# A change to a kernel

A Trainium2 kernel in Tile for eight cores. Each change is traced through the code before it is run; then its result is given, and at the end why.

## The inputs

From the reference program:

~~~python
D_MODEL = 1024
BATCH = 1
SEQ = 4096
DEPTH = 1
MIX_WIDTH = D_MODEL
CONV_WIDTH = MIX_WIDTH // 2
ATTN_HEADS = 8
HEAD_DIM = (MIX_WIDTH - CONV_WIDTH) // ATTN_HEADS
ATTN_WIDTH = ATTN_HEADS * HEAD_DIM
CONV_K = 3
DILATED_CONFIGS = ((128, 1), (512, 4), (2048, 16))
Q_BLOCK = 128
NUM_BUCKETS = 32
MAX_DISTANCE = 1024
EPS = 1e-6
NEG = -1e30
kernel_name = "hybrid_shortconv_dilated_attn_block"
_drawn_inputs = setup_float32
def setup_float32(seed: int = 0) -> dict:
    key = jax.random.key(0)
    ks = jax.random.split(key, 9)
    proj_cols = 4 * CONV_WIDTH + 4 * ATTN_WIDTH
    x = jax.random.normal(ks[0], (BATCH, SEQ, D_MODEL), jnp.float32)
    norm_w = 1.0 + 0.05 * jax.random.normal(ks[1], (D_MODEL,), jnp.float32)
    w_in = jax.random.normal(ks[2], (D_MODEL, proj_cols), jnp.float32) * D_MODEL ** -0.5
    conv_w = jax.random.normal(ks[3], (CONV_K, CONV_WIDTH), jnp.float32) * CONV_K ** -0.5
    conv_b = 0.01 * jax.random.normal(ks[4], (CONV_WIDTH,), jnp.float32)
    q_norm_w = 1.0 + 0.05 * jax.random.normal(ks[5], (HEAD_DIM,), jnp.float32)
    k_norm_w = 1.0 + 0.05 * jax.random.normal(ks[6], (HEAD_DIM,), jnp.float32)
    rel_bias = 0.5 * jax.random.normal(ks[7], (NUM_BUCKETS, ATTN_HEADS), jnp.float32)
    w_out = jax.random.normal(ks[8], (MIX_WIDTH, D_MODEL), jnp.float32) * MIX_WIDTH ** -0.5
    return {"x": x, "norm_w": norm_w, "w_in": w_in, "conv_w": conv_w, "conv_b": conv_b,
            "q_norm_w": q_norm_w, "k_norm_w": k_norm_w, "rel_bias": rel_bias, "w_out": w_out}
def setup_float32(seed=0):
    import zlib
    import numpy as np
    out = dict(_drawn_inputs(seed))
    spreads = {}
    factors = {'conv_b': 8.0, 'q_norm_w': 8.0, 'k_norm_w': 8.0, 'rel_bias': 3.227}
    for name, (base, spread) in spreads.items():
        noise = np.random.default_rng([zlib.crc32(name.encode()), seed]).standard_normal(out[name].shape)
        drawn = base * np.exp(spread * noise) if base else spread * noise
        out[name] = __import__('jax').numpy.asarray(drawn.astype(out[name].dtype))
    for name, factor in factors.items():
        out[name] = (out[name] * factor).astype(out[name].dtype)
    return out
def setup_inputs():
    return {k: jnp.asarray(v).astype(jnp.bfloat16) for k, v in setup_float32(0).items()}
~~~

## The kernel

This version passes the check below.

~~~python
import contextlib
import math
import numpy as np
import concourse.bass as bass
from concourse import mybir
F32 = mybir.dt.float32
F16 = mybir.dt.float16
BF16 = mybir.dt.bfloat16
ACT = mybir.ActivationFunctionType
ALU = mybir.AluOpType
ALL = [list(range(8))]
NEG = -1e30
EPS = 1e-6
DIL = (1, 4, 16)
def input_shard_spec():
    return {}
def _bucket(rel):
    n = np.abs(rel)
    nf = np.maximum(n, 1).astype(np.float32)
    large = 8 + (np.log(nf / np.float32(8)) / np.float32(math.log(128.0)) * np.float32(8)).astype(np.int32)
    large = np.minimum(large, 15)
    return np.where(rel > 0, 16, 0) + np.where(n < 8, n, large)
def _consts():
    onehot = np.zeros((33, 3, 512), np.float32)
    for g, d in enumerate(DIL):
        for i in range(512):
            rel = i - 255
            if abs(rel) <= 64:
                onehot[int(_bucket(np.array(rel * d))), g, i] = 1.0
            else:
                onehot[32, g, i] = NEG
    p = np.arange(128)
    sel = np.zeros((128, 40, 128), np.float32)
    s = 0
    for d in (4, 16):
        w = 128 // d
        for r in range(d):
            sel[:, s, :] = (p[None, :] % d == r) & (p[None, :] // d == p[:, None] % w)
            s += 1
    for d in (4, 16):
        w = 128 // d
        for t in range(d):
            sel[:, s, :] = (p[None, :] // w == t) & (p[None, :] % w == p[:, None] // d)
            s += 1
    msk = np.zeros((128, 40), np.float32)
    msk[:, 0:4] = p[:, None] // 32 == np.arange(4)[None]
    msk[:, 4:20] = p[:, None] // 8 == np.arange(16)[None]
    msk[:, 20:24] = p[:, None] % 4 == np.arange(4)[None]
    msk[:, 24:40] = p[:, None] % 16 == np.arange(16)[None]
    blk = np.kron(np.eye(2), np.ones((64, 64))) / 64.0
    return onehot, sel, msk, blk
def kernel(tc, ins, outs):
    nc = tc.nc
    import ml_dtypes
    from concourse.libnrt import PhysicalAddress, get_dma_mask_from_physical, logical_to_physical_core_id
    bf = ml_dtypes.bfloat16
    xf = ins["x"].rearrange("b s d -> (b s) d")
    outf = outs[0].rearrange("b s d -> (b s) d")
    onehot_np, sel_np, msk_np, blk_np = _consts()
    hm_np = np.ones((8, 8, 1), np.float32)
    hm_np[0, 0] = 0.0
    hm_np[7, 7] = 0.0
    blob_np = np.concatenate([np.eye(128), blk_np, msk_np], axis=1)
    c_blob = nc.inline_tensor(blob_np.astype(bf), name="c_blob")
    c_onehot = nc.inline_tensor(onehot_np.astype(bf).reshape(33, 1536), name="c_onehot")
    c_sel = nc.inline_tensor(sel_np.astype(bf).reshape(128, 40 * 128), name="c_sel")
    c_hm = nc.inline_tensor(hm_np, name="c_hm")
    bline = nc.dram_tensor("bline", [3, 128 * 512 + 512], BF16)
    vdram = nc.dram_tensor("vdram", [4096, 64], F16)
    KB = 1024
    ET = mybir.EngineType
    pid = nc.partition_id()
    first = pid == 0
    nc.scalar.preload_act_table_set("natural_log_exp_and_others")
    with (
        tc.sbuf_pool(name="const", bufs=1) as cp,
        tc.sbuf_pool(name="ovl", bufs=1) as op,
        tc.sbuf_pool(name="work", bufs=2) as wp,
        tc.psum_pool(name="ps", bufs=4) as pp,
        contextlib.ExitStack() as stack,
    ):
        stack.enter_context(tc.manual_schedule(engines={ET.PE, ET.Activation, ET.DVE, ET.Pool, ET.SP}))
        nwB = op.tile([128, 1024], BF16, name="nwB", offset=110 * KB)
        xs = cp.tile([128, 4, 1024], BF16, name="xs")
        for j in range(4):
            nc.sync.dma_start(out=xs[:, j, :], in_=xf[bass.ds(pid * 128 + 1024 * j, 128), :])
            if j == 1:
                nc.sync.dma_start(out=nwB[:], in_=ins["norm_w"].rearrange("(o c) -> o c", o=1).to_broadcast((128, 1024)))
        zero = cp.tile([128, 512], BF16, name="zero")
        nc.vector.memset(zero[:], 0.0)
        epsb = cp.tile([128, 1], F32, name="epsb")
        nc.vector.memset(epsb[:], EPS)
        blob = cp.tile([128, 296], BF16, name="blob")
        nc.scalar.dma_start(out=blob[:], in_=c_blob[:, :])
        blk, msk = blob[:, 128:256], blob[:, 256:296]
        rb = cp.tile([33, 1], BF16, name="rb")
        nc.vector.memset(rb[:], 1.0)
        nc.gpsimd.dma_start(out=rb[0:32, :], in_=ins["rel_bias"][:, bass.ds(pid, 1)], allow_slow_non_contiguous=True)
        small = cp.tile([128, 2], BF16, name="small")
        nc.gpsimd.dma_start(out=small[0:64, 0:1], in_=ins["q_norm_w"].rearrange("(c o) -> c o", o=1))
        nc.gpsimd.dma_start(out=small[64:128, 0:1], in_=ins["k_norm_w"].rearrange("(c o) -> c o", o=1))
        onehot = op.tile([33, 3, 512], BF16, name="onehot", offset=104 * KB)
        nc.gpsimd.dma_start(out=onehot[:], in_=c_onehot.rearrange("k (g w) -> k g w", g=3))
        ident = cp.tile([128, 128], F16, name="ident")
        nc.vector.tensor_copy(out=ident[:], in_=blob[:, 0:128])
        wsrc = ins["w_in"].rearrange("(k p) c -> p k c", p=128)
        wsec = {}
        def load_sec(name, sec, off):
            wsec[name] = op.tile([128, 8, 512], BF16, name="w" + name, offset=off)
            nc.sync.dma_start(out=wsec[name][:], in_=wsrc[:, :, 512 * sec : 512 * sec + 512])
        load_sec("v", 6, 16 * KB)
        wqk = op.tile([128, 8, 2, 512], BF16, name="wqk", offset=0)
        for hh in range(2):
            for s in range(2):
                c0 = 2048 + 512 * s + 256 * hh
                nc.sync.dma_start(out=wqk[:, :, s, 256 * hh : 256 * hh + 256], in_=wsrc[:, :, c0 : c0 + 256])
        xh = cp.tile([8, 1024], BF16, name="xh")
        nc.sync.dma_start(out=xh[0:1, :], in_=xf[bass.ds((pid * 128 + 4095) & 4095, 1), :])
        nc.sync.dma_start(out=xh[1:4, :], in_=xf[1023 : 1023 + 3072, :].rearrange("(j r) d -> j r d", j=3)[:, bass.ds(pid * 128, 1), :])
        nc.sync.dma_start(out=xh[4:7, :], in_=xf[128 : 128 + 3072, :].rearrange("(j r) d -> j r d", j=3)[:, bass.ds(pid * 128, 1), :])
        nc.sync.dma_start(out=xh[7:8, :], in_=xf[bass.ds((pid * 128 + 3200) & 4095, 1), :])
        hm = cp.tile([8, 1], F32, name="hm")
        nc.sync.dma_start(out=hm[:], in_=c_hm[bass.ds(pid, 1), :, :].rearrange("o r c -> (o r) c"))
        cwr = cp.tile([16, 128], BF16, name="cwr")
        nc.sync.dma_start(out=cwr[0:12, :], in_=ins["conv_w"].rearrange("t (b c) -> (t b) c", c=128))
        nc.sync.dma_start(out=cwr[12:16, :], in_=ins["conv_b"].rearrange("(b c) -> b c", c=128))
        load_sec("za", 7, 24 * KB)
        load_sec("zc", 3, 32 * KB)
        load_sec("gb", 1, 40 * KB)
        load_sec("u", 0, 48 * KB)
        load_sec("gc", 2, 56 * KB)
        sel = cp.tile([128, 40, 128], BF16, name="sel")
        woc = cp.tile([128, 4, 1024], BF16, name="woc")
        warm = pp.tile([128, 512], F32, name="O", bufs=2)
        def dummies(n):
            for i in range(n):
                nc.tensor.matmul(warm[:], zero[:, 0:128], zero[:], start=True, stop=True, skip_group_check=True)
        dummies(14)
        hT = op.tile([128, 8, 4, 128], F16, name="hT", offset=96 * KB)
        hTh = cp.tile([128, 8, 8], F16, name="hTh")
        vs = op.tile([128, 8, 4, 64], F16, name="vs", offset=72 * KB)
        def norm_scale(src, n):
            ss = wp.tile([128, 1], F32, name="ss", bufs=4)
            junk = wp.tile([128, 1024], BF16, name="junk", bufs=1)
            nc.scalar.activation(out=junk[0:n, :], in_=src, func=ACT.Square, accum_out=ss[0:n, :])
            lg = wp.tile([128, 1], F32, name="lg", bufs=4)
            nc.scalar.activation(out=lg[0:n, :], in_=ss[0:n, :], func=ACT.Ln, scale=1.0 / 1024, bias=epsb[0:n, :])
            rs = wp.tile([128, 1], F32, name="rs", bufs=4)
            nc.scalar.activation(out=rs[0:n, :], in_=lg[0:n, :], func=ACT.Exp, scale=-0.5)
            return rs
        def norm_mul(src, rs, n):
            hn = wp.tile([128, 1024], F16, name="hn", bufs=2)
            nc.vector.scalar_tensor_tensor(out=hn[0:n, :], in0=src, scalar=rs[0:n, :], in1=nwB[0:n, :], op0=ALU.mult, op1=ALU.mult)
            return hn
        def v_proj(j):
            ps = pp.tile([128, 512], F32, name="mm", bufs=2)
            for k in range(8):
                nc.tensor.matmul(ps[:], hT[:, k, j, :], wsec["v"][:, k, :], start=(k == 0), stop=(k == 7))
            nc.scalar.copy(out=vs[:, :, j, :], in_=ps[:].rearrange("p (h e) -> p h e", h=8))
        rss = [norm_scale(xs[:, j, :], 128) for j in range(4)]
        for j in range(4):
            hn = norm_mul(xs[:, j, :], rss[j], 128)
            pt = pp.tile([128, 8, 128], F16, name="s")
            for k in range(8):
                nc.tensor.transpose(pt[:, k, :], hn[:, 128 * k : 128 * k + 128], ident[:])
            if j % 2:
                nc.scalar.copy(out=hT[:, :, j, :], in_=pt[:])
            else:
                nc.vector.tensor_copy(out=hT[:, :, j, :], in_=pt[:])
            if j:
                v_proj(j - 1)
            else:
                dummies(4)
        nrm = cp.tile([128, 1], F32, name="nrm")
        nc.vector.tensor_copy(out=nrm[:], in_=small[:, 0:1])
        nc.vector.tensor_scalar(out=nrm[0:64, :], in0=nrm[0:64, :], scalar1=0.125, scalar2=None, op0=ALU.mult)
        v_proj(3)
        with tc.collective(replica_groups=ALL, shared_outs=[vdram[:, :]], sems=1, stream="v") as cc:
            inc = cc.remote_dma_broadcast_einops(
                vdram.rearrange("(j r t) e -> t r j e", j=4, r=8), vs[:], remote_sem=cc.sems[0], rearrange="R t S j e -> S t R j e")
            cc.wait_inc(cc.sems[0], inc, acquire=[vdram[:, :]])
        qks = op.tile([128, 4, 8, 128], F16, name="qks", offset=64 * KB)
        lhsb = cp.tile([33, 128], BF16, name="lhsb")
        bl = op.tile([128, 3, 512], BF16, name="bl", offset=107 * KB)
        tab = cp.tile([128, 3, 384], BF16, name="tab")
        cw = cp.tile([128, 16], F32, name="cw")
        def qk_proj(h):
            ps = pp.tile([128, 512], F32, name="mm", bufs=2) if h % 2 else pp.tile([128, 512], F32, name="s")
            for k in range(8):
                for s in range(2):
                    nc.tensor.matmul(ps[64 * s : 64 * s + 64, :], wqk[:, k, s, 64 * h : 64 * h + 64], hT[:, k, :, :],
                                     start=(k == 0), stop=(k == 7))
            sq = wp.tile([128, 512], BF16, name="sq")
            nc.scalar.activation(out=sq[:], in_=ps[:], func=ACT.Square)
            return ps, sq
        def qk_norm(h, ps, sq):
            pn = pp.tile([128, 512], F32, name="O", bufs=2)
            nc.tensor.matmul(pn[:], blk, sq[:], start=True, stop=True)
            lg = wp.tile([128, 512], F32, name="f5", bufs=4)
            nc.scalar.activation(out=lg[:], in_=pn[:], func=ACT.Ln, bias=epsb[:])
            rs = wp.tile([128, 512], F32, name="f5", bufs=4)
            nc.scalar.activation(out=rs[:], in_=lg[:], func=ACT.Exp, scale=-0.5)
            nc.vector.scalar_tensor_tensor(out=qks[:, :, h, :], in0=ps[:].rearrange("p (j t) -> p j t", j=4), scalar=nrm[:],
                                           in1=rs[:].rearrange("p (j t) -> p j t", j=4),
                                           op0=ALU.mult, op1=ALU.mult)
        def bias_line(g):
            if g == 0:
                nc.vector.tensor_copy(out=lhsb[:], in_=rb[:].to_broadcast((33, 128)))
            pb = pp.tile([128, 512], F32, name="s")
            nc.tensor.matmul(pb[:], lhsb[:], onehot[:, g, :], start=True, stop=True)
            nc.vector.tensor_copy(out=bl[:, g, :], in_=pb[:])
        prev = None
        for h in range(8):
            cur = qk_proj(h)
            if prev:
                qk_norm(h - 1, *prev)
            prev = cur
            if h < 3:
                bias_line(h)
            elif h == 3:
                nc.sync.dma_start(out=bline[:, 0 : 128 * 512].rearrange("g (q w) -> q g w", w=512), in_=bl[:])
                rsh = norm_scale(xh[:], 8)
                nc.vector.tensor_tensor(out=rsh[0:8, :], in0=rsh[0:8, :], in1=hm[:], op=ALU.mult)
                hnh = norm_mul(xh[:], rsh, 8)
            elif h == 5:
                pt = pp.tile([128, 8, 8], F16, name="s")
                for k in range(8):
                    nc.tensor.transpose(pt[:, k, :], hnh[0:8, 128 * k : 128 * k + 128], ident[0:8, 0:8])
                nc.vector.tensor_copy(out=hTh[:], in_=pt[:])
            elif h == 6:
                nc.sync.dma_start(out=tab[:], in_=bline[:, 127 : 127 + 128 * 511].rearrange("g (q w) -> q g w", w=511)[:, :, 0:384])
                nc.sync.dma_start(out=sel[:], in_=c_sel.rearrange("p (s q) -> p s q", s=40))
                nc.sync.dma_start(out=woc[:], in_=ins["w_out"][0:512, :].rearrange("(b p) n -> p b n", p=128))
                pw = pp.tile([128, 16], F32, name="s")
                nc.tensor.matmul(pw[:], cwr[:], ident[0:16, 0:16], start=True, stop=True)
                nc.vector.tensor_scalar(out=cw[:], in0=pw[:], scalar1=0.5, scalar2=None, op0=ALU.mult)
        NT = {0: 32, 1: 8, 2: 2}
        def tiles_of(half):
            return {
                0: [(0, 0, 16 * half + t) for t in range(16)],
                1: [(1, r, 4 * half + t) for r in range(4) for t in range(4)],
                2: [(2, r, half) for r in range(16)],
            }
        def start_of(g, pi):
            return min(max(2 * pi - 1, 0), 2 * NT[g] - 4)
        asil = cp.tile([128, 8, 2, 128], BF16, name="asil")
        pc = cp.tile([128, 4, 4, 130], BF16, name="pc")
        yc = cp.tile([128, 4, 512], BF16, name="yc")
        v4s = "p (j t) -> p j t"
        us = {}
        dg = cp.tile([128, 12, 128], BF16, name="dg")
        def posts(name, cb, ps):
            if name in ("za", "zc"):
                th = wp.tile([128, 512], F32, name="f5", bufs=4)
                out = asil[:, 2 * cb : 2 * cb + 2, :, :].rearrange("p h f t -> p (h f t)") if name == "za" else yc[:, cb, :]
                return [(1, lambda: nc.scalar.activation(out=th[:], in_=ps[:], func=ACT.Tanh, scale=0.5)),
                        (6, lambda: nc.vector.scalar_tensor_tensor(out=out, in0=th[:], scalar=1.0, in1=ps[:], op0=ALU.add, op1=ALU.mult))]
            if name == "gb":
                return [(2, lambda: nc.vector.tensor_tensor(out=yc[:, cb, :], in0=ps[:], in1=yc[:, cb, :], op=ALU.mult))]
            if name == "u":
                us[cb] = wp.tile([128, 512], F32, name="f5", bufs=4)
                return [(2, lambda: nc.vector.tensor_copy(out=us[cb][:], in_=ps[:]))]
            if name == "gc":
                return [(2, lambda: nc.vector.tensor_tensor(out=pc[:, cb, :, 1:129], in0=ps[:].rearrange(v4s, j=4),
                                                            in1=us[cb][:].rearrange(v4s, j=4), op=ALU.mult))]
            return [(2, lambda: nc.vector.scalar_tensor_tensor(out=yc[:, cb, :], in0=ps[:], scalar=cw[:, 12 + cb : 13 + cb], in1=yc[:, cb, :],
                                                               op0=ALU.add, op1=ALU.mult))]
        cnt = [0]
        def projections(items):
            late = []
            def tick():
                for e in late:
                    e[0] -= 1
                for e in [e for e in late if e[0] <= 0]:
                    late.remove(e)
                    e[1]()
            for name, cb in items:
                if name == "halo":
                    ph = pp.tile([128, 2, 4, 2, 4], F32, name="O", bufs=2)
                    for s, nm_ in enumerate(("u", "gc")):
                        for c in range(4):
                            for k in range(8):
                                nc.tensor.matmul(ph[:, s, c, :, :], wsec[nm_][:, k, 128 * c : 128 * c + 128], hTh[:, k, :],
                                                 start=(k == 0), stop=(k == 7))
                            tick()
                            yield
                    uh = wp.tile([128, 4, 2, 4], F32, name="uh", bufs=1)
                    nc.vector.tensor_copy(out=uh[:], in_=ph[:, 0])
                    nc.vector.tensor_tensor(out=pc[:, :, :, 0:130:129].rearrange("p b j s -> p b s j"), in0=ph[:, 1], in1=uh[:], op=ALU.mult)
                    continue
                cnt[0] += 1
                ps = pp.tile([128, 512], F32, name=("O", "mm", "mm")[cnt[0] % 3], bufs=2)
                if name == "za":
                    for hh in range(2):
                        for k in range(8):
                            for jj in range(2):
                                c0 = 64 * (2 * cb + hh)
                                nc.tensor.matmul(ps[64 * jj : 64 * jj + 64, 256 * hh : 256 * hh + 256], wsec["za"][:, k, c0 : c0 + 64],
                                                 hT[:, k, jj::2, :], start=(k == 0), stop=(k == 7))
                            if k % 2:
                                tick()
                                if (hh, k) != (1, 7):
                                    yield
                    late += [list(e) for e in posts(name, cb, ps)]
                    yield
                    continue
                n = 3 if name == "cv" else 8
                for k in range(n):
                    if name == "cv":
                        lhs, rhs = dg[:, 4 * k + cb, :], pc[:, cb, :, k : k + 128]
                    else:
                        lhs, rhs = wsec[name][:, k, 128 * cb : 128 * cb + 128], hT[:, k, :, :]
                    nc.tensor.matmul(ps[:], lhs, rhs, start=(k == 0), stop=(k == n - 1))
                    tick()
                    if k < n - 1:
                        yield
                late += [list(e) for e in posts(name, cb, ps)]
                yield
            while late:
                tick()
                yield
        zap = projections([("za", m) for m in range(4)])
        for _ in range(5):
            next(zap)
        qk_norm(7, *prev)
        qkT = op.tile([128, 4096], F16, name="qkT", offset=80 * KB)
        with tc.collective(replica_groups=ALL, shared_outs=[qkT[:]], sems=1, stream="qk") as cc:
            inc = 0
            for j in range(4):
                inc += cc.remote_dma_broadcast_einops(
                    qkT[:, 1024 * j : 1024 * j + 1024].rearrange("p (r t) -> p r t", r=8), qks[:, j, :, :], remote_sem=cc.sems[0],
                    rearrange="R p S t -> S p R t")
            cc.wait_inc(cc.sems[0], inc, acquire=[qkT[:]])
        qksw = op.tile([128, 4096], F16, name="qksw", offset=88 * KB)
        nc.sync.dma_start(out=qksw[0:64, :], in_=qkT[64:128, :])
        nc.sync.dma_start(out=qksw[64:128, :], in_=qkT[0:64, :])
        for n in range(12):
            nc.vector.tensor_scalar(out=dg[:, n, :], in0=blob[:, 0:128], scalar1=cw[:, n : n + 1], scalar2=None, op0=ALU.mult)
        for _ in zap:
            pass
        va = [qkT[:].rearrange("p (i d) -> p d i", d=d) for d in DIL]
        vb = [qksw[:].rearrange("p (i d) -> p d i", d=d) for d in DIL]
        P, NM, DN = {}, {}, {}
        def scores(half, steps):
            tl = tiles_of(half)
            for g in range(3):
                P[half, g] = op.tile([128, 16, 256], F16, name=f"P{half}{g}", offset=24 * KB * half + 8 * KB * (2 - g))
            nm = NM[half] = wp.tile([128, 3, 16], F32, name="nm")
            dn = DN[half] = wp.tile([128, 3, 16], F32, name="dn")
            for g in (2, 1, 0):
                for i0 in range(0, 16, 4):
                    banks = [pp.tile([128, 2, 256], F32, name="s") for _ in range(2)]
                    off = {}
                    for i in range(i0, i0 + 4):
                        _, r, pi = tl[g][i]
                        s = start_of(g, pi)
                        qs, ks = slice(128 * pi, 128 * pi + 128), slice(64 * s, 64 * s + 256)
                        ps = banks[i % 2][:, (i - i0) // 2, :]
                        if i % 2 == 0:
                            nc.tensor.matmul(ps, va[g][0:64, r, qs], vb[g][0:64, r, ks], start=True, stop=True)
                        else:
                            nc.tensor.matmul(ps, vb[g][64:128, r, qs], va[g][64:128, r, ks], start=True, stop=True)
                        off[i] = 128 - (128 * pi - 64 * s)
                    for i in range(i0, i0 + 4):
                        sp = wp.tile([128, 256], F32, name="sp", bufs=4)
                        nc.vector.tensor_tensor_reduce(out=sp[:], in0=banks[i % 2][:, (i - i0) // 2, :], in1=tab[:, g, off[i] : off[i] + 256], scale=-1.0,
                                                       scalar=3e38, op0=ALU.add, op1=ALU.min, accum_out=nm[:, g, i : i + 1])
                        nc.scalar.activation(out=P[half, g][:, i, :], in_=sp[:], func=ACT.Exp, scale=-1.0, bias=nm[:, g, i : i + 1],
                                             accum_out=dn[:, g, i : i + 1])
                        if i % 2:
                            steps(8 * (2 - g) + i // 2)
        vt = {}
        def load_v():
            v1o = op.tile([128, 31, 64], F16, name="v1o", offset=64 * KB)
            nc.sync.dma_start(out=v1o[:], in_=vdram[64 : 64 + 31 * 128, :].rearrange("(n p) e -> p n e", p=128))
            for n in range(31):
                vt[(0, 0, 2 * n + 1)] = v1o[:, n, :]
            v1e = op.tile([128, 4, 64], F16, name="v1e", offset=64 * KB + 3968)
            nc.sync.dma_start(out=v1e[:, 0:2, :], in_=vdram[0:256, :].rearrange("(n p) e -> p n e", p=128))
            nc.sync.dma_start(out=v1e[:, 2:4, :], in_=vdram[4096 - 256 : 4096, :].rearrange("(n p) e -> p n e", p=128))
            for i, n in enumerate((0, 2, 60, 62)):
                vt[(0, 0, n)] = v1e[:, i, :]
            v4 = op.tile([128, 15, 4, 64], F16, name="v4", offset=64 * KB + 4480)
            nc.sync.dma_start(out=v4[:, 0:8, :, :].rearrange("p n r e -> p n (r e)"), in_=vdram.rearrange("(n p r) e -> p n (r e)", p=128, r=4))
            nc.sync.dma_start(out=v4[:, 8:15, :, :].rearrange("p n r e -> p n (r e)"),
                              in_=vdram[256 : 256 + 7 * 512, :].rearrange("(n p r) e -> p n (r e)", p=128, r=4))
            for r in range(4):
                for n in range(8):
                    vt[(1, r, 2 * n)] = v4[:, n, r, :]
                for n in range(7):
                    vt[(1, r, 2 * n + 1)] = v4[:, 8 + n, r, :]
            v16 = op.tile([128, 2, 16, 64], F16, name="v16", offset=64 * KB + 12160)
            nc.sync.dma_start(out=v16[:].rearrange("p n d e -> p n (d e)"), in_=vdram.rearrange("(n p d) e -> p n (d e)", n=2, d=16))
            for n in range(2):
                for r in range(16):
                    vt[(2, r, 2 * n)] = v16[:, n, r, :]
        COM = {}
        def weights_a(half, g):
            nm, dn = NM[half], DN[half]
            if half not in COM:
                COM[half] = wp.tile([128, 3, 2, 16], F32, name="com")
            com = COM[half]
            eng = nc.gpsimd if g == 2 else nc.vector
            d, m0, s0 = ((4, 0, 0), (16, 4, 4))[g - 1]
            n = 16 // d
            st = wp.tile([128, d, 4, n], BF16, name=f"st{g}")
            for q, src in ((0, nm), (2, dn)):
                sv = src[:, g, :].rearrange("p (r n) -> p r n", n=n)
                eng.tensor_copy(out=st[:, :, q, :], in_=sv)
                eng.tensor_tensor(out=st[:, :, q + 1, :], in0=sv, in1=st[:, :, q, :], op=ALU.subtract)
            X = wp.tile([128, d, 4 * n, d], BF16, name=f"X{g}", bufs=1)
            eng.tensor_tensor(
                out=X[:],
                in0=st[:].rearrange("p r q n -> p r (q n)").unsqueeze(3).to_broadcast((128, d, 4 * n, d)),
                in1=msk[:, m0 : m0 + d].unsqueeze(1).unsqueeze(1).to_broadcast((128, d, 4 * n, d)),
                op=ALU.mult)
            yield
            pm = pp.tile([128, 64], F32, name="mm", bufs=2)
            for r in range(d):
                nc.tensor.matmul(pm[:], sel[:, s0 + r, :], X[:, r, :, :].rearrange("p q t -> p (q t)"),
                                 start=(r == 0), stop=(r == d - 1))
            yield
            lo = wp.tile([128, 64], F32, name="lo")
            nc.vector.tensor_copy(out=lo[:], in_=pm[:])
            lov = lo[:].rearrange("p (a b n) -> p a b n", a=2, b=2)
            nc.vector.tensor_tensor(out=com[:, g, :, :], in0=lov[:, :, 0, :], in1=lov[:, :, 1, :], op=ALU.add)
            yield
        WG = {}
        def weights_b(half):
            nm, dn, com = NM[half], DN[half], COM[half]
            nc.vector.tensor_copy(out=com[:, 0, 0, :], in_=nm[:, 0, :])
            nM = wp.tile([128, 16], F32, name="nM")
            nc.vector.tensor_tensor(out=nM[:], in0=com[:, 0, 0, :], in1=com[:, 1, 0, :], op=ALU.min)
            nc.vector.tensor_tensor(out=nM[:], in0=nM[:], in1=com[:, 2, 0, :], op=ALU.min)
            ew = wp.tile([128, 3, 16], F32, name="ew")
            nc.vector.tensor_tensor(out=ew[:], in0=nM[:].unsqueeze(1).to_broadcast((128, 3, 16)), in1=com[:, :, 0, :], op=ALU.subtract)
            nc.vector.tensor_copy(out=com[:, 0, 1, :], in_=dn[:, 0, :])
            nc.scalar.activation(out=ew[:], in_=ew[:], func=ACT.Exp)
            yield
            zt = wp.tile([128, 3, 16], F32, name="zt")
            nc.vector.scalar_tensor_tensor(out=zt[:], in0=ew[:], scalar=2.0, in1=com[:, :, 1, :], op0=ALU.mult, op1=ALU.mult)
            zs = wp.tile([128, 16], F32, name="zs")
            nc.vector.tensor_tensor(out=zs[:], in0=zt[:, 0, :], in1=zt[:, 1, :], op=ALU.add)
            nc.vector.tensor_tensor(out=zs[:], in0=zs[:], in1=zt[:, 2, :], op=ALU.add)
            nc.vector.reciprocal(zs[:], zs[:])
            wg = wp.tile([128, 3, 16], F32, name="wg")
            nc.vector.tensor_tensor(out=wg[:, 0, :], in0=ew[:, 0, :], in1=zs[:], op=ALU.mult)
            w16 = wp.tile([128, 2, 16], F16, name="w16")
            nc.vector.tensor_tensor(out=w16[:], in0=ew[:, 1:3, :], in1=zs[:].unsqueeze(1).to_broadcast((128, 2, 16)), op=ALU.mult)
            yy = {}
            for g, d, m0, s0 in ((1, 4, 20, 20), (2, 16, 24, 24)):
                npair = 16 // d
                X = yy[g] = wp.tile([128, d, d, npair], F16, name=f"Y{g}", bufs=1)
                src = w16[:, g - 1, :].rearrange("p (n t) -> p t n", t=d)
                nc.vector.tensor_tensor(
                    out=X[:],
                    in0=src.unsqueeze(2).to_broadcast((128, d, d, npair)),
                    in1=msk[:, m0 : m0 + d].unsqueeze(1).unsqueeze(3).to_broadcast((128, d, d, npair)),
                    op=ALU.mult)
            yield
            pm = pp.tile([128, 2, 16], F32, name="mm", bufs=2)
            for g, d, m0, s0 in ((1, 4, 20, 20), (2, 16, 24, 24)):
                for t in range(d):
                    nc.tensor.matmul(pm[:, g - 1, :], sel[:, s0 + t, :], yy[g][:, t, :, :].rearrange("p r n -> p (r n)"),
                                     start=(t == 0), stop=(t == d - 1))
            yield
            nc.vector.tensor_copy(out=wg[:, 1:3, :], in_=pm[:])
            WG[half] = wg
            yield
        def groups_of(half):
            groups = [(0, [t0, t0 + 8, t0 + 1, t0 + 9]) for t0 in (0, 2, 4, 6)]
            groups += [(1, [4 * r, 4 * r + 2, 4 * r + 1, 4 * r + 3]) for r in range(4)]
            groups += [(2, list(range(4 * q, 4 * q + 4))) for q in range(4)]
            return groups
        units = [(half, gi) for half in range(2) for gi in range(12)]
        PTS, OS, started = {}, {}, {}
        def att_scale(u, engs):
            half, gi = units[u]
            g, idx = groups_of(half)[gi]
            wg = WG[half]
            for n, i in enumerate(idx):
                pslice, w1 = P[half, g][:, i, :], wg[:, g, i : i + 1]
                e = engs[n % len(engs)]
                if e == "P":
                    nc.gpsimd.tensor_scalar(out=pslice, in0=pslice, scalar1=w1, scalar2=1.0, op0=ALU.mult, op1=ALU.mult)
                elif e == "D":
                    nc.vector.tensor_scalar(out=pslice, in0=pslice, scalar1=w1, scalar2=None, op0=ALU.mult)
                else:
                    nc.scalar.mul(pslice, pslice, w1)
        def att_T(u):
            half, gi = units[u]
            g, idx = groups_of(half)[gi]
            pt = pp.tile([128, 4, 2, 128], F16, name="s")
            for n, i in enumerate(idx):
                for c in range(2):
                    nc.tensor.transpose(pt[:, n, c, :], P[half, g][:, i, 128 * c : 128 * c + 128], ident[:])
            PT = PTS[u] = wp.tile([128, 4, 2, 128], F16, name="PT", bufs=3)
            if u % 2:
                nc.vector.tensor_copy(out=PT[:], in_=pt[:])
            else:
                nc.scalar.copy(out=PT[:], in_=pt[:])
        def att_PV(u):
            half, gi = units[u]
            tl = tiles_of(half)
            g, idx = groups_of(half)[gi]
            if gi == 0:
                OS[half] = [pp.tile([128, 512], F32, name="O", bufs=2) for _ in range(2)]
                started[half] = set()
            O, PT, beg = OS[half], PTS[u], started[half]
            for n0 in (0, 2):
                for c in range(2):
                    for n in (n0, n0 + 1):
                        i = idx[n]
                        _, r, pi = tl[g][i]
                        lhs = vt[(g, r, start_of(g, pi) + 2 * c)]
                        if g == 0:
                            jj, b = i // 8, (i % 8) // 4
                            parts = [(jj, b, O[b][64 * jj : 64 * jj + 64, 128 * (i % 4) : 128 * (i % 4) + 128], slice(0, 128))]
                        elif g == 1:
                            jj, b = (i % 4) // 2, i % 2
                            parts = [(jj, b, O[b][64 * jj : 64 * jj + 64, :].rearrange("p (i d) -> p d i", d=4)[:, r, :], slice(0, 128))]
                        else:
                            parts = [(jj, b, O[b][64 * jj : 64 * jj + 64, :].rearrange("p (i d) -> p d i", d=16)[:, r, :],
                                      slice(64 * jj + 32 * b, 64 * jj + 32 * b + 32)) for b in range(2) for jj in range(2)]
                        for jj, b, o_ap, cs in parts:
                            nc.tensor.matmul(o_ap, lhs, PT[:, n, c, cs], start=((jj, b) not in beg), stop=True, skip_group_check=True)
                            beg.add((jj, b))
        def chip(arm):
            rank = arm.logical % 8
            phys = [logical_to_physical_core_id(arm.logical - rank + r, arm.node_id_4) for r in range(8)]
            pas = [PhysicalAddress.from_phys(p, node_id=arm.node_id_4) for p in phys]
            return rank, phys, pas
        YR, YA, PA, RES = {}, {}, {}, {}
        def y_send(half):
            ysend = wp.tile([128, 2, 512], BF16, name="ysend", bufs=1)
            nc.scalar.copy(out=ysend[:, 0, :], in_=OS[half][0][:])
            nc.vector.tensor_copy(out=ysend[:, 1, :], in_=OS[half][1][:])
            yr = YR[half] = wp.tile([128, 8, 128], BF16, name="yr", bufs=1)
            with tc.collective(replica_groups=ALL, shared_outs=[yr[:]], sems=1, stream=f"y{half}") as cc:
                inc = cc.remote_dma_broadcast_einops(yr[:], ysend[:].rearrange("p b (r t) -> p (b r) t", r=4), remote_sem=cc.sems[0],
                                                     rearrange="R p S t -> S p R t")
                cc.wait_inc(cc.sems[0], inc, acquire=[yr[:]])
        def y_gate(half):
            ya = YA[half] = wp.tile([128, 8, 128], BF16, name="ya", bufs=1)
            for b in range(2):
                nc.vector.tensor_tensor(out=ya[:, 4 * b : 4 * b + 4, :], in0=YR[half][:, 4 * b : 4 * b + 4, :],
                                        in1=asil[:, 4 * b : 4 * b + 4, half, :], op=ALU.mult)
        def o_conv(half, n, tag):
            for jj in range(2):
                j = 2 * half + jj
                cs = slice(512 * n, 512 * n + 512)
                pa = PA[half, n, jj] = pp.tile([128, 512], F32, name=tag, bufs={"mm": 2, "s": 4}[tag])
                nc.tensor.matmul(pa[:], blob[:, 0:128], xs[:, j, cs], start=True, stop=False)
                for cb in range(4):
                    nc.tensor.matmul(pa[:], yc[:, cb, 128 * j : 128 * j + 128], woc[:, cb, cs], start=False, stop=False)
        def o_attn(half, n):
            if n == 0:
                RES[half] = wp.tile([128, 4, 512], BF16, name="res", bufs=1)
            for h in range(8):
                for jj in range(2):
                    rows = slice(64 * jj, 64 * jj + 64)
                    nc.tensor.matmul(PA[half, n, jj][:], YA[half][rows, h, :], woa[h // 4][rows, h % 4, 512 * n : 512 * n + 512], start=False, stop=(h == 7))
            nc.vector.tensor_copy(out=RES[half][:, 2 * n, :], in_=PA[half, n, 0][:])
            nc.scalar.copy(out=RES[half][:, 2 * n + 1, :], in_=PA[half, n, 1][:])
        def o_send(half):
            offs = ((80, 88, 96, 104), (0, 8, 16, 80))[half]
            gat = [op.tile([128, 8, 512], BF16, name=f"gat{half}{i}", offset=offs[i] * KB) for i in range(4)]
            with tc.collective(replica_groups=ALL, shared_outs=[g_[:] for g_ in gat], sems=4, stream=f"o{half}") as cc:
                for arm in tc.SwitchCoreId([mybir.EngineType.Pool]):
                    rank, phys, pas = chip(arm)
                    masks = [get_dma_mask_from_physical(p, phys[0]) for p in phys]
                    for i in range(4):
                        cc.remote_dma(gat[i][:, rank, :], RES[half][:, i, :], remote_sem=cc.sems[i], pid=pas[0].pnc, routing_id=pas[0].rid,
                                      dma_engine_mask=masks[rank])
                    if rank == 0:
                        for i in range(4):
                            cc.wait_inc(cc.sems[i], sum(m.bit_count() for m in masks), acquire=[gat[i][:]])
            for i in range(4):
                j, n = 2 * half + i % 2, i // 2
                nc.sync.dma_start(out=outf[1024 * j : 1024 * j + 1024, 512 * n : 512 * n + 512].rearrange("(r p) n -> p r n", r=8),
                                  in_=gat[i][:], cond=first)
        zproj = projections([("zc", cb) for cb in range(4)] + [("gb", cb) for cb in range(4)] + [("halo", 0)])
        cproj = projections([("u", cb) for cb in range(4)] + [("gc", 0), ("gc", 1), ("cv", 0), ("gc", 2), ("cv", 1), ("gc", 3), ("cv", 2), ("cv", 3)])
        def run(gen, n):
            for _ in range(n):
                if next(gen, gen) is gen:
                    break
        wa = {}
        def steps0(t):
            run(zproj, 3)
            if t in (9, 17):
                wa[0] = weights_a(0, 2 if t == 9 else 1)
            if t in (9, 11, 13, 17, 19, 21):
                run(wa[0], 1)
        woa = []
        def load_woa(i):
            w = op.tile([128, 4, 1024], BF16, name=f"woa{i}", offset=(48 + 8 * i) * KB)
            woa.append(w)
            for jj in range(2):
                nc.sync.dma_start(out=w[64 * jj : 64 * jj + 64, :, :],
                                  in_=ins["w_out"][512 + 256 * i : 768 + 256 * i, :].rearrange("(h p) n -> p h n", p=64))
        def steps1(t):
            run(cproj, 3 + t % 2)
            if t == 0:
                wa[2] = weights_b(0)
            if t < 5:
                run(wa[2], 1)
            if t == 14:
                load_woa(0)
            if 6 <= t < 18:
                att_scale(t - 6, "P")
            if t == 8:
                wa[1] = weights_a(1, 2)
                run(wa[1], 1)
            if t in (17, 19):
                run(wa[1], 1)
            if t == 18:
                wa[3] = weights_a(1, 1)
            if t in (18, 21, 23):
                run(wa[3], 1)
        load_v()
        scores(0, steps0)
        run(zproj, 999)
        scores(1, steps1)
        run(cproj, 999)
        load_woa(1)
        wb = weights_b(1)
        att_T(0)
        att_T(1)
        for u in range(24):
            if u < 5:
                run(wb, 1)
            if u + 2 < 24:
                att_T(u + 2)
            if 6 <= u < 18:
                att_scale(u + 6, "PDPA" if u < 11 else "DDAD")
            att_PV(u)
            if u == 11:
                y_send(0)
            elif u == 14:
                o_conv(0, 0, "mm")
            elif u == 16:
                y_gate(0)
                o_attn(0, 0)
            elif u == 18:
                o_conv(0, 1, "mm")
            elif u == 20:
                o_attn(0, 1)
                o_send(0)
        y_send(1)
        o_conv(1, 0, "mm")
        o_conv(1, 1, "s")
        y_gate(1)
        o_attn(1, 0)
        o_attn(1, 1)
        o_send(1)
~~~

## The check

Each version is built for the chip and then run in the instruction-level simulator with its race detector on. The run must end, and the outputs must be finite and agree with the reference within bounds. A version can fail by a data race, a semaphore race, a deadlock, NaN or inf, wrong values, a read of memory that it has not written, or a refusal by the build. The simulator fills memory that was never written with NaN and refuses most reads of bytes that still belong to an earlier tile. Tile gives a tile its slot at its first write; tiles of one tag take their slots in the order in which the code first writes them, while other ready work may be reordered; a deadlock over slots is found when the kernel is built. The race detector takes semaphore waits and drains, with what follows from them, as order. Queue order serves between TensorE's matmuls and transposes, except in the row-tile case below; on another engine it does not order a compute instruction's write after an earlier compute instruction's read, whatever the distance. It also counts as data races, when nothing orders them, two engines on one PSUM bank and 32-partition quadrant, reads included; two matmuls from different row tiles of one tiling mode into one bank and quadrant; and two Pool instructions in which different Q7 cores both read or both write the same 16 partitions, the cores being counted from each operand's start partition. A wait on an engine's compute instruction covers its earlier compute instructions. Most reads of SBUF or PSUM bytes last written under another tensor's name are refused, padding included.

## Change 1, to the kernel above

~~~diff
--- before.py
+++ after.py
@@ -289,7 +289,7 @@
                     nc.vector.tensor_tensor(out=pc[:, :, :, 0:130:129].rearrange("p b j s -> p b s j"), in0=ph[:, 1], in1=uh[:], op=ALU.mult)
                     continue
                 cnt[0] += 1
-                ps = pp.tile([128, 512], F32, name=("O", "mm", "mm")[cnt[0] % 3], bufs=2)
+                ps = pp.tile([128, 512], F32, name=("mm", "mm", "O")[cnt[0] % 3], bufs=2)
                 if name == "za":
                     for hh in range(2):
                         for k in range(8):
@@ -319,9 +319,13 @@
             while late:
                 tick()
                 yield
-        zap = projections([("za", m) for m in range(4)])
-        for _ in range(5):
-            next(zap)
+        side = projections([(nm_, c) for nm_ in ("za", "zc", "gb") for c in range(4)] + [("halo", 0)] + [("u", c) for c in range(4)]
+                           + [("gc", 0), ("gc", 1), ("cv", 0), ("gc", 2), ("cv", 1), ("gc", 3), ("cv", 2), ("cv", 3)])
+        def run(gen, n):
+            for _ in range(n):
+                if next(gen, gen) is gen:
+                    break
+        run(side, 5)
         qk_norm(7, *prev)
         qkT = op.tile([128, 4096], F16, name="qkT", offset=80 * KB)
         with tc.collective(replica_groups=ALL, shared_outs=[qkT[:]], sems=1, stream="qk") as cc:
@@ -336,8 +340,7 @@
         nc.sync.dma_start(out=qksw[64:128, :], in_=qkT[0:64, :])
         for n in range(12):
             nc.vector.tensor_scalar(out=dg[:, n, :], in0=blob[:, 0:128], scalar1=cw[:, n : n + 1], scalar2=None, op0=ALU.mult)
-        for _ in zap:
-            pass
+        run(side, 36)
         va = [qkT[:].rearrange("p (i d) -> p d i", d=d) for d in DIL]
         vb = [qksw[:].rearrange("p (i d) -> p d i", d=d) for d in DIL]
         P, NM, DN = {}, {}, {}
@@ -415,7 +418,7 @@
                 in1=msk[:, m0 : m0 + d].unsqueeze(1).unsqueeze(1).to_broadcast((128, d, 4 * n, d)),
                 op=ALU.mult)
             yield
-            pm = pp.tile([128, 64], F32, name="mm", bufs=2)
+            pm = pp.tile([128, 64], F32, name="s")
             for r in range(d):
                 nc.tensor.matmul(pm[:], sel[:, s0 + r, :], X[:, r, :, :].rearrange("p q t -> p (q t)"),
                                  start=(r == 0), stop=(r == d - 1))
@@ -458,7 +461,7 @@
                     in1=msk[:, m0 : m0 + d].unsqueeze(1).unsqueeze(3).to_broadcast((128, d, d, npair)),
                     op=ALU.mult)
             yield
-            pm = pp.tile([128, 2, 16], F32, name="mm", bufs=2)
+            pm = pp.tile([128, 2, 16], F32, name="s")
             for g, d, m0, s0 in ((1, 4, 20, 20), (2, 16, 24, 24)):
                 for t in range(d):
                     nc.tensor.matmul(pm[:, g - 1, :], sel[:, s0 + t, :], yy[g][:, t, :, :].rearrange("p r n -> p (r n)"),
@@ -550,9 +553,10 @@
                 j = 2 * half + jj
                 cs = slice(512 * n, 512 * n + 512)
                 pa = PA[half, n, jj] = pp.tile([128, 512], F32, name=tag, bufs={"mm": 2, "s": 4}[tag])
-                nc.tensor.matmul(pa[:], blob[:, 0:128], xs[:, j, cs], start=True, stop=False)
+                if jj:
+                    nc.tensor.matmul(pa[:], blob[:, 0:128], xs[:, j, cs], start=True, stop=False)
                 for cb in range(4):
-                    nc.tensor.matmul(pa[:], yc[:, cb, 128 * j : 128 * j + 128], woc[:, cb, cs], start=False, stop=False)
+                    nc.tensor.matmul(pa[:], yc[:, cb, 128 * j : 128 * j + 128], woc[:, cb, cs], start=(jj == 0 and cb == 0), stop=False)
         def o_attn(half, n):
             if n == 0:
                 RES[half] = wp.tile([128, 4, 512], BF16, name="res", bufs=1)
@@ -560,34 +564,29 @@
                 for jj in range(2):
                     rows = slice(64 * jj, 64 * jj + 64)
                     nc.tensor.matmul(PA[half, n, jj][:], YA[half][rows, h, :], woa[h // 4][rows, h % 4, 512 * n : 512 * n + 512], start=False, stop=(h == 7))
-            nc.vector.tensor_copy(out=RES[half][:, 2 * n, :], in_=PA[half, n, 0][:])
+            nc.vector.tensor_tensor(out=RES[half][:, 2 * n, :], in0=PA[half, n, 0][:], in1=xs[:, 2 * half, 512 * n : 512 * n + 512], op=ALU.add)
             nc.scalar.copy(out=RES[half][:, 2 * n + 1, :], in_=PA[half, n, 1][:])
-        def o_send(half):
+        def o_send(half, ns):
             offs = ((80, 88, 96, 104), (0, 8, 16, 80))[half]
-            gat = [op.tile([128, 8, 512], BF16, name=f"gat{half}{i}", offset=offs[i] * KB) for i in range(4)]
-            with tc.collective(replica_groups=ALL, shared_outs=[g_[:] for g_ in gat], sems=4, stream=f"o{half}") as cc:
+            ids = [2 * n + jj for n in ns for jj in range(2)]
+            gat = {i: op.tile([128, 8, 512], BF16, name=f"gat{half}{i}", offset=offs[i] * KB) for i in ids}
+            with tc.collective(replica_groups=ALL, shared_outs=[gat[i][:] for i in ids], sems=len(ids), stream=f"o{half}{ns[0]}") as cc:
                 for arm in tc.SwitchCoreId([mybir.EngineType.Pool]):
                     rank, phys, pas = chip(arm)
                     masks = [get_dma_mask_from_physical(p, phys[0]) for p in phys]
-                    for i in range(4):
-                        cc.remote_dma(gat[i][:, rank, :], RES[half][:, i, :], remote_sem=cc.sems[i], pid=pas[0].pnc, routing_id=pas[0].rid,
+                    for k, i in enumerate(ids):
+                        cc.remote_dma(gat[i][:, rank, :], RES[half][:, i, :], remote_sem=cc.sems[k], pid=pas[0].pnc, routing_id=pas[0].rid,
                                       dma_engine_mask=masks[rank])
                     if rank == 0:
-                        for i in range(4):
-                            cc.wait_inc(cc.sems[i], sum(m.bit_count() for m in masks), acquire=[gat[i][:]])
-            for i in range(4):
+                        for k, i in enumerate(ids):
+                            cc.wait_inc(cc.sems[k], sum(m.bit_count() for m in masks), acquire=[gat[i][:]])
+            for i in ids:
                 j, n = 2 * half + i % 2, i // 2
                 nc.sync.dma_start(out=outf[1024 * j : 1024 * j + 1024, 512 * n : 512 * n + 512].rearrange("(r p) n -> p r n", r=8),
                                   in_=gat[i][:], cond=first)
-        zproj = projections([("zc", cb) for cb in range(4)] + [("gb", cb) for cb in range(4)] + [("halo", 0)])
-        cproj = projections([("u", cb) for cb in range(4)] + [("gc", 0), ("gc", 1), ("cv", 0), ("gc", 2), ("cv", 1), ("gc", 3), ("cv", 2), ("cv", 3)])
-        def run(gen, n):
-            for _ in range(n):
-                if next(gen, gen) is gen:
-                    break
         wa = {}
         def steps0(t):
-            run(zproj, 3)
+            run(side, 3)
             if t in (9, 17):
                 wa[0] = weights_a(0, 2 if t == 9 else 1)
             if t in (9, 11, 13, 17, 19, 21):
@@ -600,15 +599,15 @@
                 nc.sync.dma_start(out=w[64 * jj : 64 * jj + 64, :, :],
                                   in_=ins["w_out"][512 + 256 * i : 768 + 256 * i, :].rearrange("(h p) n -> p h n", p=64))
         def steps1(t):
-            run(cproj, 3 + t % 2)
+            run(side, 3)
             if t == 0:
                 wa[2] = weights_b(0)
-            if t < 5:
+            if t in (0, 2, 5, 7):
                 run(wa[2], 1)
             if t == 14:
                 load_woa(0)
-            if 6 <= t < 18:
-                att_scale(t - 6, "P")
+            if 8 <= t < 20:
+                att_scale(t - 8, "P")
             if t == 8:
                 wa[1] = weights_a(1, 2)
                 run(wa[1], 1)
@@ -620,9 +619,8 @@
                 run(wa[3], 1)
         load_v()
         scores(0, steps0)
-        run(zproj, 999)
         scores(1, steps1)
-        run(cproj, 999)
+        run(side, 999)
         load_woa(1)
         wb = weights_b(1)
         att_T(0)
@@ -637,20 +635,21 @@
             att_PV(u)
             if u == 11:
                 y_send(0)
+            elif u == 12:
+                o_conv(0, 0, "mm")
             elif u == 14:
-                o_conv(0, 0, "mm")
-            elif u == 16:
                 y_gate(0)
                 o_attn(0, 0)
-            elif u == 18:
+                o_send(0, (0,))
+            elif u == 15:
                 o_conv(0, 1, "mm")
-            elif u == 20:
+            elif u == 16:
                 o_attn(0, 1)
-                o_send(0)
+                o_send(0, (1,))
         y_send(1)
         o_conv(1, 0, "mm")
         o_conv(1, 1, "s")
         y_gate(1)
         o_attn(1, 0)
         o_attn(1, 1)
-        o_send(1)
+        o_send(1, (0, 1))
~~~

### Trace

1. The diff in order.
- Projection PSUM tag: `("mm", "mm", "O")[cnt[0] % 3]`; tags `mm` and `O`, two banks each.
- `zap`, `zproj` and `cproj` become one generator `side`; `run` moves up; five steps run before `qk_norm(7)`, then `run(side, 36)` replaces the drain of `zap`.
- `weights_a` and `weights_b`: `pm` moves from `mm` to `s` (four banks).
- `o_conv`: the identity matmul runs for `jj` = 1 only; for `jj` = 0 the start flag moves to `cb == 0`.
- `o_attn`: the even RES slices get `tensor_tensor` with `xs` in place of a copy.
- `o_send(half, ns)`: one or two n per collective; `gat` becomes a dict, with sems indexed by k and stream `o{half}{ns[0]}`.
- `steps0`/`steps1`: `run(side, 3)`; `weights_b(0)` at t = 0, 2, 5, 7; `att_scale(t - 8)` for t = 8..19.
- Both `run(...proj, 999)` become `run(side, 999)` after `scores(1)`.
- Main loop: `o_conv(0,0)` at u=12, gate/attn/send at 14, `o_conv(0,1)` at 15, attn/send at 16.

2. Generator count. A za item ticks on odd k in both hh, giving 8 yields with the final one; four give 32. zc, gb, u and gc give 32 each, halo 8, the four cv 12. Cumulative ends: za 32, zc 64, gb 96, halo 104, u 136, all 180 plus a tail for late posts. `run` takes 5+36 = 41 before `scores(0)`, so zc0 is complete and zc1 has one step. za3's posts (delays 1 and 6) fall within zc0's 8 ticks, so `asil` is complete. `scores(0)` has 24 calls of 3: 41+72 = 113, one step into u1. `scores(1)` brings 185 resumptions at most, and `run(side, 999)` finishes.

3. Are weights overwritten before the last projection that reads them? P12, P11 and P10 lie at 24, 32 and 40 KB, over wza, wzc and wgb. They are first written in `scores(1)`, when count 113 is past 96. `load_woa(0)` at 48 KB lies over wu, which u and halo read. At t=14 the run precedes it in `steps1`, so the count is 113+45 = 158, past 136 and 104. `load_woa(1)` at 56 KB lies over wgc and follows the full drain. hT at 96 KB is next covered by gat02 at u=16. Every reader is written before its overlay.

4. Projection banks. cnt starts at 1, so `O` takes cnt 2, 5, 8, 11, 14, 17, 20, 23 and `mm` the rest, with halo on `O` between 12 and 13. First trip: cnt 1 on `mm` displaces the h=5 `ps`, read by `qk_norm(5)` at h=6. cnt 3 displaces the h=7 `ps`, read by `qk_norm(7)` after five steps, while cnt 3 starts after 16 yields. cnt 2 takes `O` from pn6, already read.
Middle: halo displaces zc3 (cnt 8), whose posts ended in gb0; cnt 14 displaces gb2; cnt 17 displaces `ph`, read on the resume that starts u0.
Last: cv1 (21) displaces gc1 (18), whose post at 2 ticks falls inside cv0's three. gc3 (22) displaces cv0 and cv3 (24) displaces cv1, with gc3's eight ticks between cv1 and cv3. cv2 (23) displaces gc0. No slot is wanted before its reader has been written in program order.

5. Late posts across the joined lists. `f5` has four slots: a `th` lives for ticks 1 to 6, and us0..us3 then take all four. gc0 reads us0 with no other f5 tile taken in between. zc posts to `yc` precede the gb post on the same cb. The halo writes columns 0 and 129 of `pc` before u0, and each gc post lands before its cv: gc1's in cv0, gc2's in the first ticks of cv1, gc3's in cv2 before cv3. The order is sound.

6. Can `pm` on `s` starve the scores? A group of four tiles takes two `s` banks; odd t ends a group, with both banks read. In half 0, pm is written at t=11 and read by `lo` at t=13. With group 10-11 on s0, s1, pm takes s2, group 12-13 takes s3, s0, and group 14-15 takes s1 and s3, which is read before `lo`. The same spacing holds at 19/21, and in half 1 at 5/7 (`weights_b`), 17/19 and 21/23. For `weights_b(1)`, pm is written at u=2 and copied at u=3, before `att_T(5)`; four slots hold T3, pm, T4 and one more. No cycle over slots appears.

7. `weights_b(0)` runs four times instead of five. Its yields: ew, Y, matmul, then `WG[half] = wg` before the fourth. The fourth run is at t=7, while the first `att_scale(0)` is at t=8. Units 0..11 are scaled at t=8..19; 12..23 are scaled in the u loop as before. `weights_a(1, 2)` starts at t=8, and g=2 of half 1 ended at t=7. The suspicion of an unscaled unit or missing `wg` closes here.

8. Residual arithmetic. For `jj` = 0, `start=(jj == 0 and cb == 0)` opens the bank at cb 0. For `jj` = 1 the identity matmul opens it and cb 0 has start False. The Trainium skill's PSUM page says the first matmul of a group must clear the bits, and exactly one does in each bank. The DVE add reads one PSUM tensor in fp32 and one SBUF bf16 slice and writes bf16 to SBUF; that page allows one PSUM input. `xs[:, 2 * half, ...]` equals j for jj = 0. `xs` is a `const` tile loaded at the start and never rewritten. The residual is counted once.

9. Output tiles and `mm` in the tail. `o_conv(0,0)` at u=12 takes both `mm` banks, free after the drain. `o_attn(0,0)` reads them at u=14, `o_conv(0,1)` retakes them at 15, and attn reads at 16. OS[1] takes `O` at u=12 after `y_send(0)` at 11. `woa` halves are both written, and `y_gate(0)` fills YA before use. yr and ya have one buffer each: the second halves follow `o_attn(0,1)`. The earlier placement keeps every producer ahead.

10. Split sends. ns=(0,) gives ids [0, 1], ns=(1,) gives [2, 3], and half 1 all four. RES index 2n+jj matches ids, and the output j and n follow from i. Could `o_attn(0,1)` write RES under the first send? It writes slices 2 and 3; the send reads 0 and 1. Sem k is paired between `remote_sem=cc.sems[k]` and its wait, with the same mask sum. gat00..03 at 80..112 KB lie over qkT, qksw, hT and onehot/bl/nwB, all read by then. gat13 at 80 KB follows gat00's output DMA, as a tile overlay.

11. Could rank 0's Pool wait stall the other cores? At u=14 it waits for their RES slices. They need y0 from rank 0, sent at u=11, earlier on its Pool. Pool scaling in the loop exists only for u < 11, so no local Pool work that the awaited slices need sits behind the wait. The second collective and y1 follow in the same order on every core. The internals of `tc.collective`, with its ready signals and semaphore supply, are not printed; the extra stream has a distinct name.

12. Weighing. No fault was found in counts, slots, overlays or numbers. The riskiest access is P1x or `woa0` over projection weights; the counts 113 and 158 against 96 and 136 close it. Next is `pm` on `s`, closed by its odd t. The remaining doubt lies in the third output collective. The forecast is a pass.

Verdict before the run: it passes the check (chance of passing: 84 in 100).

### Result

The version passed the check.

## Why change 1 passed

A near version deadlocked:

~~~text
concourse.bass_interp.DeadlockException: Deadlock detected!
Tile woa1_1629 (needed by I-1630, InstDMACopy from kernel.py::599) is waiting for a slot of tag 'offset=57344 bytes=8192 bufs=1 align_bytes=32' of pool 'ovl' (bufs=1); all of that tag's slots are held by wgc_164.
Tile mm_1513 (needed by I-1514, InstMatmult from kernel.py::423) is waiting for a slot of tag 'mm' (without tag= or offset=, a tile's tag is its name) of pool 'ps' (bufs=2); all of that tag's slots are held by mm_1492, mm_1507.
If the tiles on a line above must be live at the same time, raise bufs= for their tag or give some of them another tag.
[cut]
~~~

From that version to this one:

~~~diff
--- before.py
+++ after.py
@@ -419,5 +419,5 @@
                 op=ALU.mult)
             yield
-            pm = pp.tile([128, 64], F32, name="mm", bufs=2)
+            pm = pp.tile([128, 64], F32, name="s")
             for r in range(d):
                 nc.tensor.matmul(pm[:], sel[:, s0 + r, :], X[:, r, :, :].rearrange("p q t -> p (q t)"),
@@ -462,5 +462,5 @@
                     op=ALU.mult)
             yield
-            pm = pp.tile([128, 2, 16], F32, name="mm", bufs=2)
+            pm = pp.tile([128, 2, 16], F32, name="s")
             for g, d, m0, s0 in ((1, 4, 20, 20), (2, 16, 24, 24)):
                 for t in range(d):
~~~

The weakest place is the first write of `pm` in `weights_a`. By recount, `side` has been resumed 41 + 72 = 113 times after `scores(0)` and 113 + 54 = 167 times at t = 17 of `scores(1)`. cv1 (cnt 21, `mm`) ends at 166 and gc3 (cnt 22, `mm`) has written one matmul. cv1's post needs two ticks and has had one, so both `mm` slots are held.

The near version then ran `pm = pp.tile([128, 64], F32, name="mm", bufs=2)`. Its message names `mm_1513` at the `weights_a` matmul, with the slots held by `mm_1492` and `mm_1507`. These are cv1 and gc3: the gaps between 1492, 1507 and 1513 equal the tiles and instructions that the code writes between them. The kernel is under `manual_schedule`: gc3's other matmuls sit behind `pm` on PE, and cv1's post sits on DVE behind reads of the next scores, whose matmuls are also behind `pm`. gc3 also reads `wgc`, which is why `woa1` waits.

With `pm = pp.tile([128, 64], F32, name="s")`, t = 17 ends a group of scores. Both `s` banks of that group have their readers written, and the next group takes two of four slots before `lo` is written at t = 19. The rule comes from the code and the message: with all slots of a tag held, a slot must not be wanted ahead of its holders' last accesses when each of those accesses waits on work behind the wanting write in engine order.

On a chip. No chip run of this version is shown, and a pass in the simulator leaves that open.

The trace in hindsight. The forecast was right. Step 6 decided it: `pm` at odd t, four `s` slots, `lo` two steps later. It did not ask what the old tag would have done: at 167 resumptions both `mm` slots are held.

Step 11 is false in "At u=14 it waits for their RES slices" as a "Pool wait": `cc.wait_inc` only declares the count and holds no engine; later accesses to the acquired `gat` tiles wait. Its conclusion stands, since no wait for the peers' slices holds Pool there. Its "earlier on its Pool" for the y0 send rested on `y_send(0)` at u=11.

The counts 41, 113, 158, 180 and 185 hold on recount. The pass settles, in the simulator, the doubt about the third output collective.

To carry over. When separate work generators are joined into one and a different PSUM tile is taken between their steps, count which item is suspended at that step and whether the previous item's delayed reader is already written. Under `manual_schedule`, if both slots of the tag are held there and their holders' last accesses sit behind work that is itself behind the tile's first write, the tile waits on work behind it.
